# A change to a kernel

A Trainium2 kernel in raw Bass. Each change is traced through the code before it is run; then its result is given, and at the end why.

## The inputs

From the reference program:

~~~python
D_MODEL = 1024
BATCH = 1
SEQ = 512
DEPTH = 2
DEC_BATCH = 8
DEC_SEQ = 1
PAST_LEN = 2048
PAGE_SIZE = 128
N_A_LAYERS = DEPTH // 2
N_B_LAYERS = DEPTH - N_A_LAYERS
GROUP_CH = 16
N_GROUPS = D_MODEL // GROUP_CH
STATE_P = 64
DT_MIN = 0.001
DT_MAX = 0.1
N_HEADS = 16
HEAD_NOPE = 64
HEAD_ROPE = 32
HEAD_V = 64
KV_RANK = 256
Q_RANK = 384
ROPE_BASE = 10000.0
Q_BLOCK = 128
D_FF = 2816
FFN_RES = 0.5
EPS = 1e-6
NEG_BIG = -1e30
kernel_name = "yoco_s5_mla_macaron_step"
~~~

The reference program's inputs, by name, type and shape:

~~~text
x_prompt: float32 [1, 512, 1024]
x_sample: float32 [8, 1, 1024]
state_s5_re: float32 [1, 8, 64, 64]
state_s5_im: float32 [1, 8, 64, 64]
cache_ckv: float32 [160, 128, 256]
cache_kpe: float32 [160, 128, 32]
page_table: int32 [8, 16]
ffn_norm: float32 [2, 2, 1024]
ffn_w_gate: float32 [2, 2, 1024, 2816]
ffn_w_up: float32 [2, 2, 1024, 2816]
ffn_w_down: float32 [2, 2, 2816, 1024]
mix_norm: float32 [2, 1024]
s5_a_re: float32 [1, 64, 64]
s5_a_im: float32 [1, 64, 64]
s5_log_dt: float32 [1, 64]
s5_b_re: float32 [1, 64, 64, 16]
s5_b_im: float32 [1, 64, 64, 16]
s5_c_re: float32 [1, 64, 16, 64]
s5_c_im: float32 [1, 64, 16, 64]
s5_d: float32 [1, 1024]
s5_w_glu_v: float32 [1, 1024, 1024]
s5_w_glu_g: float32 [1, 1024, 1024]
mla_w_dq: float32 [1, 1024, 384]
mla_q_norm: float32 [1, 384]
mla_w_uq: float32 [1, 384, 16, 96]
mla_qn_norm: float32 [1, 64]
mla_qr_norm: float32 [1, 32]
mla_w_o: float32 [1, 1024, 1024]
kv_in_norm: float32 [1024]
kv_w_dkv: float32 [1024, 288]
kv_c_norm: float32 [256]
kv_kpe_norm: float32 [32]
kv_w_uk: float32 [256, 16, 64]
kv_w_uv: float32 [256, 16, 64]
~~~

## The kernel

This version passes the check below. Parts that the changes do not touch are left out, as marked.

~~~python
import math
from contextlib import ExitStack
import numpy as np
import concourse.bass as bass
from concourse import mybir
# ... lines 6 to 11 stand in the diff
P = 128
D = 1024
KD = D // P
SEQ = 512
NB = 8
TOK = SEQ + NB
# ... lines 18 to 21 left out
HF = NF // 2
EPS = 1e-6
NG = 64
GC = 16
NS = 64
# ... lines 27 to 30 left out
QP = 4
NPAIR = NG // 2
NH = 16
DN = 64
DR = 32
DQ = DN + DR
DV = 64
R = 256
RT = R // P
QR = 384
QT = QR // P
# ... lines 42 to 46 left out
SCALE = float(DQ) ** -0.5
HP = 32
# ... lines 49 to 54 left out
C_ID, C_MASK, C_ROT, C_BD = 0, 128, 256, 384
C_COS, C_SIN = 512, 512 + TOK
C_ST = C_SIN + TOK
C_PAR = C_ST + 64
C_IND = C_PAR + 2
C_INR = C_IND + HP + 2 * (NH // 2 - 1)
C_S32 = C_INR + HP + 4 * (NH // 4 - 1)
# ... lines 62 to 69 stand in the diff
XQ = 48
INV2PI = 1.0 / (2.0 * math.pi)
MAGIC = 12582912.0
TWO_PI = (6.28125, 0.0019350051879882812, 3.01991598e-07)
# ... lines 74 to 100 left out
class Slots:
# ... lines 102 to 104 left out
        self.at = {}
    def add(self, name, nk, dmas=1):
        self.at.setdefault(name, len(self.nk))
        self.nk.append(nk)
        self.dmas.append(dmas)
    def arrived(self, n):
        return 16 * sum(self.dmas[m] for m in range(n % 2, n + 1, 2))
def plan():
    s = Slots()
    def ffn(name):
        for _ in range(2 * NF):
            s.add(name, KD)
        for _ in range(2 * KD):
            s.add(name + "d", HF)
    ffn("ffn00")
    for _ in range(2 * KD):
        s.add("glu", KD)
    ffn("ffn01")
    s.add("kv", KD)
    s.add("kv", KD)
    s.add("kv", KD, 4)
    ffn("ffn10")
    for _ in range(QT):
# ... lines 128 to 135 stand in the diff
    return s
class Chain:
    def __init__(self, eng, sem):
        self.eng, self.sem, self.n = eng, sem, 0
    def __call__(self, ins):
        self.n = self.n + 1
        ins.then_inc(self.sem, 1)
        self.eng.wait_ge(self.sem, self.n)
def yoco_step(nc, inp, out):
    slots = plan()
    total = len(slots.nk)
    at = slots.at
    ctx = ExitStack()
    with ctx:
        def take(scope, *tensors):
            return [scope.enter_context(nc.sbuf_tensor(*t)) for t in tensors]
        def sem(name):
            return ctx.enter_context(nc.semaphore(name))
# ... lines 154 to 157 left out
        xh, xl = take(ctx, ("xh", [P, KD, TOK], F32R), ("xl", [P, KD, TOK], F32R))
        x, sq, ta, tb, cst, gain, cT, kpT, ones, epsc, sd, rstd, rstc, rbc = take(
# ... lines 160 to 163 left out
        raw = take(ctx, *[(f"raw{j}", [P, HF * P], F32) for j in range(2)])
# ... lines 165 to 190 left out
        with ExitStack() as s:
            qlat, qpe, snew = take(s, ("qlat", [P, RT, NB, HP], F32), ("qpe", [P, NB, 4, HP], F32),
                                   ("snew", [NB, NB, HP], F32))
            with ExitStack() as m:
                qq, chh, chl = take(m, ("qq", [P, NQT, TOK], F32), ("chh", [P, RT, TOK], F32R),
                                    ("chl", [P, RT, TOK], F32R))
                with ExitStack() as a:
                    cqf, cqh, cql, qsq, uk, ukT = take(
# ... lines 199 to 208 stand in the diff
                    ("cbT", [P, RT, PAST], F32), ("kbT", [P, 4, P], F32), ("mb", [P, NB], F32), ("nmb", [P, NB], F32),
                    ("lb", [P, NB], F32), ("pb", [P, KB], F32), ("pbT", [P, NQ, P], F32), ("ob", [P, NB, R], F32),
                    ("mrow", [NB, NQ, HP], F32), ("lrow", [NB, NQ, HP], F32), ("grow1", [NB, HP], F32),
                    ("nrow", [NB, HP], F32), ("trow", [NB, HP], F32), ("own_s", [NB, HP], F32), ("own_w", [NB, NB, HP], F32))
        ps = ctx.enter_context(nc.psum_tensor("ps", [P, 8, 512], F32))
        xsm = tb[:, 0, 0:2 * NPAIR * NB].rearrange("p (r n b) -> p r n b", r=2, n=NPAIR)
        nwt, wsel = (tb[:, i, 0:NB * HP].rearrange("p (b h) -> p b h", b=NB) for i in range(2))
        def prm(j, n=1):
            src, j = (cT[0:NG].rearrange("p r t -> p (r t)"), j) if j < 16 else (kpT[0:NG, :], j - 16)
# ... lines 218 to 223 left out
        ident = cst[:, C_ID:C_ID + P]
        cosT, sinT = cst[:, C_COS:C_COS + TOK], cst[:, C_SIN:C_SIN + TOK]
        w_in = [sem("w_in0"), sem("w_in1")]
        w_hi, w_lo, w_used = sem("w_hi"), sem("w_lo"), sem("w_used")
        x_in = [sem(f"x_in{j}") for j in range(5)]
        c_in, g_in, p_in, g_zero, filled = sem("c_in"), sem("g_in"), sem("p_in"), sem("g_zero"), sem("filled")
        id_in, gf_in, x_free = sem("ident_in"), sem("ffn_gain_in"), sem("x_free")
        g_tr, g_rdy, x_tr, x_upd, sq_rdy, ss_done = (sem(n) for n in ("g_tr", "g_rdy", "x_tr", "x_upd", "sq_rdy", "ss_done"))
        std_rdy, rstd_rdy, rb_rdy = sem("std_rdy"), sem("rstd_rdy"), sem("rb_rdy")
        xn_rdy, xh_rdy, xl_rdy = sem("xn_rdy"), sem("xh_rdy"), sem("xl_rdy")
        f_sig, f_g, f_u, f_t, f_h, f_hi, f_lo, g_sig = (sem(n) for n in ("f_sig", "f_g", "f_u", "f_t", "f_h", "f_hi", "f_lo", "g_sig"))
        m_zero, d_o2, t_in, s_cz, s_ue, s_uz = sem("mla_zero"), sem("dec_o_head"), sem("trig_in"), sem("s5_ct_zero"), sem("s5_u_blocks"), sem("s5_u_zero")
        s_cpi, s_lam = sem("s5_cp_im"), sem("s5_lam_done")
        dch, ach, gch = sem("dch"), sem("ach"), sem("gch")
        pa, pd, pe_p = sem("par_act"), sem("par_dve"), sem("par_pe")
        s_in, s_tr, s_u, s_z, s_be, s_mu, s_e, s_ev, s_bb, s_bp, s_wb, s_x, s_xe = (sem("s5_" + n) for n in (
            "in", "tr", "u", "zero", "be", "mu", "lam", "lam_sb", "bb", "bp", "wb", "x", "x_sb"))
        s_sn, s_cp, s_ctp, s_ct, s_kp, s_k, s_yp, s_y1, s_y2, s_y3, s_y4 = (sem("s5_" + n) for n in (
            "sample", "cp", "ct_ps", "ct", "k_ps", "k", "y_ps", "y", "y_sq", "y_arg", "y_sig"))
# ... lines 243 to 254 stand in the diff
                                      "logw", "w", "w_norm", "w_ps", "lat_ps", "fin", "of", "oh", "ol"))
        y_tr, y_sb, y_out = sem("y_tr"), sem("y_sb"), sem("y_out")
        UPD = {"load": 0, "ffn00": 8, "glu": 16, "ffn01": 24, "ffn10": 32, "wo": 40, "ffn11": 48}
        SQ = {"load": 0, "ffn00": 8, "glu": 16, "ffn01": 24, "c": 32, "kp": 34, "ffn10": 35, "dq": 43, "wo": 46}
        HID = {"ffn00": 0, "ffn01": NF, "ffn10": 2 * NF, "ffn11": 3 * NF}
        NORM = {"ffn00": 1, "s5": 2, "ffn01": 3, "kv": 4, "ckv": 5, "mla": 6, "dq": 7, "ffn11": 8}
        GEN = {"ffn00": 0, "glu": 8, "ffn01": 16, "kv": 24, "ffn10": 32, "mla": 40, "ffn11": XQ + QT}
        GAIN = {"ffn00": G_FFN[0][0], "s5": G_MIX[0], "ffn01": G_FFN[0][1], "kv": G_KV, "ffn10": G_FFN[1][0],
                "mla": G_MIX[1], "ffn11": G_FFN[1][1]}
        NEXT = {"ffn01": "kv", "ffn10": "mla"}
        XN = {"glu": 0, "dq": KD}
# ... lines 266 to 272 stand in the diff
            return ps[0:rows, b:b + 2, 0:HALF]
        def pieces(cuts, size=QTR):
            got = []
            for t in range(-(-TOK // size)):
                a, e = t * size, min(t * size + size, TOK)
                for n, (lo, hi) in enumerate(cuts):
# ... lines 279 to 281 left out
        HALVES, SPLIT = pieces([(0, HALF), (HALF, TOK)]), pieces([(0, SEQ), (SEQ, TOK)])
        def query_cols(par):
            def part(first, width, at_):
                def of_(buf, as_read=False):
                    rows = buf[par][:, 0:QT * 4 * DQ].rearrange("p (k m) -> p k m", k=QT)
                    if as_read:
# ... lines 288 to 294 stand in the diff
                         for g in range(first, past)]
                if free is not None:
                    eng.wait_ge(*free)
                for g, page in zip(range(first, past), found):
# ... lines 299 to 304 stand in the diff
            nb = NCH // NBK
            def advance(dst, src, k, w):
                both = [tmp[:, i, 0:2 * n * w].rearrange("p (r n b) -> p r n b", r=2, n=n) for i in range(2)]
                for i in range(2):
                    got = tt(both[i], mu[:, k, 2 * i:2 * i + 2, lo:hi].unsqueeze(3).to_broadcast([P, 2, n, w]),
                             src[:, i:i + 1, :, :].to_broadcast([P, 2, n, w]), ALU.mult)
# ... lines 311 to 325 left out
        def _(sp):
            sp.dma_start(xsin[:, :], inp["x_sample"][:, 0, :]).then_inc(x_in[4], 16)
# ... lines 328 to 334 left out
            def ffn(name):
                b, (l, h) = at[name], LAYER[name]
                par = b % 2
                gate = inp["ffn_w_gate"][l, h].rearrange("(k p) f -> p k f", p=P)
                up = inp["ffn_w_up"][l, h].rearrange("(k p) f -> p k f", p=P)
                down = inp["ffn_w_down"][l, h].rearrange("(k p) f -> p k f", p=P)
# ... lines 341 to 364 left out
            for r, nm_ in enumerate(("re", "im")):
                sp.dma_start(bnat[:, r, :, :], inp[f"s5_b_{nm_}"][0].rearrange("(n h) p c -> (h p) n c", h=2)).then_inc(s_in, 16)
                sp.dma_start(cz[:, r, :, :], inp[f"s5_c_{nm_}"][0].rearrange("(t g) c p -> (g c) t p", g=8)).then_inc(s_in, 16)
# ... lines 368 to 377 left out
            sp.wait_ge(w_lo, KV + 1)
            for j in range(4):
                sp.dma_start(raw[(KV + 2) % 2][:, 0:KD * P].rearrange("p (k r m) -> p k r m", k=KD, r=4)[:, :, j, :],
                             dkv[:, :, R:R + DR]).then_inc(w_in[(KV + 2) % 2], 16)
            ffn("ffn10")
            dq = inp["mla_w_dq"][0].rearrange("(k p) f -> p k f", p=P)
            for j in range(QT):
                load(DQ0 + j, (DQ0 + j) % 2, dq[:, :, j * P:j * P + P], KD)
            uq = inp["mla_w_uq"][0].rearrange("(k p) h d -> p k (h d)", p=P)
            for j in range(2):
                load(UQ0 + j, (UQ0 + j) % 2, uq[:, :, j * 4 * DQ:(j + 1) * 4 * DQ], QT, 4 * DQ)
            sp.wait_ge(w_used, DQ0)
            sp.dma_start(uk[:, :, :], inp["kv_w_uk"].rearrange("(t p) h d -> p t (h d)", p=P)).then_inc(l_in, 16)
            for j in range(2, NH // 4):
# ... lines 392 to 408 stand in the diff
            sp.wait_ge(d_pt, 16)
            pages = page_loader(sp, d_in, 0, SP_PG)
            pages(0, 0, (a_ol, NH // 2))
            pages(1, 1)
            sp.dma_start(uv[:, :, :], uvd).then_inc(d_uv, 16)
            with sp.Fori(1, NB // 2) as i:
# ... lines 415 to 420 left out
            sp.wait_ge(y_sb, KD // 2)
            sp.dma_start(out[0][0].rearrange("(t p) d -> p t d", p=P)[:, :, 0:512], yo[:, :, 0:512]).then_inc(y_out, 16)
            sp.dma_start(out[1][:, 0, 0:512], yso[:, 0:512]).then_inc(y_out, 16)
            sp.wait_ge(y_sb, KD)
            sp.dma_start(out[0][0].rearrange("(t p) d -> p t d", p=P)[:, :, 512:1024], yo[:, :, 512:1024]).then_inc(y_out, 16)
            sp.dma_start(out[1][:, 0, 512:1024], yso[:, 512:1024]).then_inc(y_out, 16)
            sp.wait_ge(y_out, 64)
            sp.wait_ge(k_out, 64)
            sp.wait_ge(s_fo, 96)
        @block.scalar
        def _(act):
# ... lines 432 to 449 left out
            def his(n, width=None):
                hi(n, n % 2, width)
# ... lines 452 to 457 left out
            def hi_loop(n0, i, step, size):
                par_ = n0 % 2
# ... lines 460 to 467 left out
            def std(tick, width, n):
# ... lines 469 to 487 left out
            def ffn(name):
# ... lines 489 to 529 left out
                def updated(d, tick, par_, upd):
# ... lines 531 to 533 left out
                    src = x[:, d, :] if isinstance(d, int) else x[:, bass.ds(d, 1), :].rearrange("p a t -> p (a t)")
# ... lines 535 to 595 left out
            def out_matrices(t):
# ... lines 597 to 599 left out
                src = ps[0:NS, 3:8, :].rearrange("p b (k q h c) -> p (b k) q h c", k=4, q=QP, h=2)
                for h in range(2):
                    rows = slice(NS * h, NS * h + NS)
# ... lines 603 to 664 left out
            for i in range(NQT):
                g, m = divmod(i, 3)
                if m == 2:
                    act.wait_ge(w_used, UQ0 + g + 1)
                else:
                    act.wait_ge(q_p, 2 * g + m + 1)
                if i >= 2:
                    act.wait_ge(q_ss, i - 1)
                tile = NH // 2 + g if m == 2 else 2 * g + m
                run(halves(qq[:, tile, :]), banks(2 * (i % 2)), ACT.Copy)
                run(halves(qsq[:, i % 2, :]), banks(2 * (i % 2)), ACT.Square).then_inc(q_ev, 1)
# ... lines 676 to 679 left out
            act.wait_ge(q_ss, NQT)
            run(sd[:, 0:QTR], ps[:, 4, 0:QTR], ACT.Sqrt, bias=epsc[:, 0:1]).then_inc(q_sd, 1)
            for i in range(NH // 2):
                act.wait_ge(l_tr, i + 1)
                run(ukT[:, i, :, :], ps[:, i % 2, 0:RT * P].rearrange("p (t m) -> p t m", t=RT), ACT.Copy).then_inc(l_ev, 1)
            act.wait_ge(l_q, 1)
            act.wait_ge(m_zero, 1)
            for h in range(2):
                for r in range(RT):
                    last = run(qlat[:, r, :, h:NH:2], ps[:, 2 + h, r * NH // 2 * NB:(r + 1) * NH // 2 * NB].rearrange("p (i b) -> p b i", b=NB), ACT.Copy)
# ... lines 690 to 739 stand in the diff
                    if q < 8:
                        run(cbT[:, q // 4, (q % 4) * 512:(q % 4) * 512 + 512], ps[:, q % 2, :], ACT.Copy).then_inc(d_ta, 1)
                    else:
                        run(kbT[:, :, :], ps[:, 0, :].rearrange("p (g k) -> p g k", g=4), ACT.Copy).then_inc(d_ta, 1)
            turned(0)
            for b in range(NB):
# ... lines 746 to 748 left out
                run(pb[:, :], ps[:, 2 + b % 2, :], ACT.Exp, bias=nmb[:, b:b + 1], scale=SCALE, accum_out=lb[:, b:b + 1]).then_inc(d_e, 1)
                act.wait_ge(d_o, b + 1)
                run(ob[:, b, :], ps[:, 5 + b % 2, 0:R], ACT.Copy).then_inc(d_oe, 1)
                if b + 1 < NB:
                    turned(b + 1)
            act.wait_ge(d_w, 1)
            run(mrow[:, :, :], mrow[:, :, :], ACT.Exp, scale=SCALE)
            run(nrow[:, :], nrow[:, :], ACT.Exp, scale=SCALE).then_inc(d_we, 1)
            act.wait_ge(d_of, 1)
            run(xh[:, :, SEQ:TOK], of[:, :, :], ACT.Copy).then_inc(d_oh, 1)
            his(WO0 + 1)
            for d in range(KD):
                if d < KD - 1:
                    his(WO0 + d + 2)
                else:
                    high_freed("ffn11", "wo")
                    act.wait_ge(x_upd, UPD["wo"] + KD)
                    high("ffn11", d)
                square(SQ["wo"] + d, (SQ["wo"] + d) % 2, x[:, d, :], (x_upd, UPD["wo"] + d + 1))
            ffn("ffn11")
        @block.vector
        def _(dve):
            own = Chain(dve, dch)
            V = nc.vector
            tt, stt, ts, copy = V.tensor_tensor, V.scalar_tensor_tensor, V.tensor_scalar, V.tensor_copy
            def lo(n, par_, width=None):
# ... lines 775 to 778 left out
                tt(wl[par_][:, 0:size], raw[par_][:, 0:size], wh[par_][:, 0:size], ALU.subtract).then_inc(w_lo, 1)
            def los(n, width=None):
                lo(n, n % 2, width)
            def los_q(n):
# ... lines 783 to 785 left out
                last.then_inc(w_lo, 1)
            def lo_loop(n0, i, step, size):
                par_ = n0 % 2
# ... lines 789 to 936 left out
            def blocks(t):
                if t >= 2:
                    dve.wait_ge(s_x, t - 1)
                for q in range(QP):
                    rows = slice(32 * q, 32 * q + 32)
# ... lines 942 to 948 left out
            for t in range(KD):
# ... lines 950 to 955 left out
                q0, q1 = (pr[:, r, 0:2 * NS].rearrange("p (r s) -> p r s", r=2) for r in range(2))
# ... lines 957 to 1070 left out
            for k in range(RT):
                dve.wait_ge(k_ch, k + 1)
                tt(chl[:, k, :], cT[:, k, :], chh[:, k, :], ALU.subtract).then_inc(k_cl, 1)
# ... lines 1074 to 1078 left out
            dve.wait_ge(q_sd, 1)
            V.reciprocal(rstc[:, 0:QTR], sd[:, 0:QTR]).then_inc(q_rs, 1)
            def rope(n):
                tile = Q_ORDER[n]
                dve.wait_ge(q_n, n + 1)
                if n >= 1:
                    dve.wait_ge(q_rdy, n)
                tt(ta[:, 0, :], qq[:, tile, :], cosT, ALU.mult)
                dve.wait_ge(q_rot, n + 1)
                own(tt(halves(tb[:, 0, :]), halves(sinT), banks(2 * (n % 2)), ALU.mult))
                tt(qq[:, tile, :], ta[:, 0, :], tb[:, 0, :], ALU.add).then_inc(q_rdy, 1)
            for n, tile in enumerate(Q_ORDER):
                dve.wait_ge(q_rb, n + 1)
                gq = G_QR if n < NH // 4 else G_QN
                stt(halves(qq[:, tile, :]), halves(qq[:, tile, :]), gain[:, gq:gq + 1], banks(4 + 2 * (n % 2)), ALU.mult, ALU.mult).then_inc(q_n, 1)
                if 1 <= n <= NH // 4:
                    rope(n - 1)
            dve.wait_ge(m_zero, 1)
# ... lines 1097 to 1164 stand in the diff
                    copy(cbT[:, q // 4, (q % 4) * 512:(q % 4) * 512 + 512], ps[:, q % 2, :]).then_inc(d_td, 1)
            turned(0)
            for b in range(NB):
                dve.wait_ge(d_s, b + 1)
                own(V.tensor_reduce(mb[:, b:b + 1], ps[:, 2 + b % 2, :], AX.X, ALU.max))
                ts(nmb[:, b:b + 1], mb[:, b:b + 1], -SCALE, None, ALU.mult).then_inc(d_m, 1)
# ... lines 1171 to 1173 left out
                copy(pbT[:, :, :], ps[:, 4, :].rearrange("p (m q) -> p m q", m=NQ)).then_inc(d_pe, 1)
# ... lines 1175 to 1186 left out
            tt(mrow[:, :, :], mrow[:, :, :], grow1[:, :].unsqueeze(1).to_broadcast([NB, NQ, HP]), ALU.subtract).then_inc(d_w, 1)
# ... lines 1188 to 1208 left out
            dve.wait_ge(d_o2, 1)
            for h in range(2):
                last = copy(of[DV * h:DV * h + DV, :, :],
                            ps[DV * h:DV * h + DV, 0, 0:NH * NB].rearrange("p (n b h) -> p n b h", n=NH // 2, b=NB)[:, :, :, h])
            last.then_inc(d_of, 1)
            dve.wait_ge(d_oh, 1)
            tt(xl[:, :, SEQ:TOK], of[:, :, :], xh[:, :, SEQ:TOK], ALU.subtract).then_inc(d_ol, 1)
            los(WO0 + 1)
            for d in range(KD):
                if d < KD - 1:
                    los(WO0 + d + 2)
                else:
                    dve.wait_ge(x_upd, UPD["wo"] + d)
                    for k in range(KD - 1):
                        low("ffn11", k, GEN["ffn11"] + k)
                dve.wait_ge(w_used, WO0 + d + 1)
                tt(halves(x[:, d, :]), halves(x[:, d, :]), banks(2 * (d % 2)), ALU.add).then_inc(x_upd, 1)
            dve.wait_ge(x_upd, UPD["wo"] + KD)
# ... lines 1227 to 1229 left out
        def _(pe):
            mm = nc.tensor.matmul
            def product(n, par_, nk, srcs, bank, width=P, ready=None, first=True, last=True, free=False, each=None):
                h_, l_, k0 = srcs
                pe.wait_ge(w_lo, n + 1)
# ... lines 1235 to 1248 left out
            X = (xh, xl, 0)
            def turn(dst, src, rows=P):
                return nc.tensor.transpose(dst, src, ident[0:rows, 0:rows])
# ... lines 1252 to 1281 left out
            def ffn(name):
                b, F, U, S, G = at[name], HID[name], UPD[name], SQ.get(name), GEN[name]
# ... lines 1284 to 1322 left out
                def down(d, n, j, prev=None):
# ... lines 1324 to 1437 left out
            def turn_out(t):
# ... lines 1439 to 1445 left out
                for k in range(2 * L + 4):
                    j, r = divmod(k, 2)
                    if j == 0:
                        src = cz[:, r, t, :]
                    elif j <= L:
                        src = cp[:, t % 2, r, (j - 1) * NS:j * NS]
                    else:
                        src = bz[:, t, r, :]
# ... lines 1454 to 1535 left out
            def mean_squares(i):
                g, m = divmod(i, 3)
                at_ = C_INR + 4 * (NH // 4 - 1 - g) if m == 2 else C_IND + 2 * (NH // 2 - 1 - 2 * g - m)
# ... lines 1539 to 1565 left out
            for n, tile in enumerate(Q_ORDER):
                if n >= 2:
                    pe.wait_ge(q_n, n - 1)
# ... lines 1569 to 1574 left out
                got.then_inc(q_rb, 1)
                if 1 <= n <= NH // 4:
                    rotated(n - 1)
            pe.wait_ge(q_n, NQT)
            pe.wait_ge(q_rdy, NH // 4)
            for r in range(RT):
                for i in range(NH // 2):
                    c = (r * (NH // 2) + i) * NB
                    for h in range(2):
                        got = mm(ps[:, 2 + h, c:c + NB], ukT[DN * h:DN * h + DN, i, r, :], qq[DN * h:DN * h + DN, i, SEQ:TOK],
                                 start=True, stop=True, skip_group_check=True)
# ... lines 1586 to 1588 left out
            for r in range(RT):
                mm(ps[0:NB, 3, 0:NB * HP], cT[:, r, SEQ:TOK], qlat[:, r, :, :].rearrange("p b h -> p (b h)"), start=r == 0, stop=False)
            got = mm(ps[0:NB, 3, 0:NB * HP], kpT[0:DR, SEQ:TOK], qpe[0:DR, :, 0, :], start=False, stop=True)
# ... lines 1592 to 1665 stand in the diff
                pe.wait_ge(d_kin[j], (b // 2 + 1) * 2 * 16 * (NPG - SP_PG))
                for q in range(9):
                    before = (5 if q % 2 == 0 else 4) * b + q // 2
                    if before:
                        pe.wait_ge(d_td if q % 2 else d_ta, before)
                    for s in range(4):
                        if q < 8:
                            src = cb[:, j, 4 * (q % 4) + s, (q // 4) * P:(q // 4) * P + P]
                        else:
                            src = kb[:, j, 4 * s:4 * s + 4, :].rearrange("p g e -> p (g e)")
# ... lines 1676 to 1739 left out
        def _(pool):
            own = Chain(pool, gch)
            G = nc.gpsimd
# ... lines 1743 to 1746 left out
            rows = [(0, 32, inp["ffn_norm"].rearrange("l s (k p) -> (l s k) p", p=P)),
# ... lines 1748 to 1791 left out
            for r in range(2):
                for h in range(2):
                    rows = slice(NS * h, NS * h + NS)
# ... lines 1795 to 1823 left out
            T(sn[:, :, :, :], sn[:, :, :, :], xsm[:, :, :, :], ALU.add).then_inc(s_sn, 1)
            pool.wait_ge(s_sn, 2)
            G.memset(ct[:, :, :, :, :], 0.0)
            G.memset(bt[:, :, :, :], 0.0).then_inc(s_cz, 1)
# ... lines 1828 to 1840 left out
            pool.dma_start(out[7][0].rearrange("(t p) r -> p t r", p=P), cko[:, :, R:R + DR]).then_inc(k_out, 16)
            pool.dma_start(out[8][:, 0, :], cks[:, 0:R]).then_inc(k_out, 16)
            pool.dma_start(out[9][:, 0, :], cks[:, R:R + DR]).then_inc(k_out, 16)
# ... lines 1844 to 1855 stand in the diff
            with_pages(1, 1)
            with pool.Fori(1, NB // 2) as i:
                for j in range(2):
# ... lines 1859 to 1866 left out
def kernel(**inputs):
# ... lines 1868 to 1872 left out
    inp = {name: nc.dram_tensor(name, a.shape, mybir.dt.from_np(a.dtype), kind="ExternalInput").ap()
# ... lines 1874 to 1878 left out
~~~

## The check

Each version is built for the chip and then run in the instruction-level simulator with its race detector on. The run must end, and the outputs must be finite and agree with the reference within bounds. A version can fail by a data race, a semaphore race, a deadlock, NaN or inf, wrong values, a read of memory that it has not written, or a refusal by the build. The simulator fills memory that was never written with NaN and refuses most reads of bytes that still belong to an earlier tile.

## Change 1, to the kernel above

~~~diff
--- before.py
+++ after.py
@@ -6,6 +6,7 @@
 F32 = mybir.dt.float32
 F32R = mybir.dt.float32r
 I32 = mybir.dt.int32
+BF16 = mybir.dt.bfloat16
 ALU = mybir.AluOpType
 ACT = mybir.ActivationFunctionType
 AX = mybir.AxisListType
@@ -62,8 +63,9 @@
 C_E4 = C_S32 + HP
 C_COLS = C_E4 + NQ
 C_GRP, C_ALL = C_COLS, C_COLS + D
-S_AT = [(0, 0), (0, P), (1, 0), (2, 0)]
-S_STEPS = [(3,), (2,), (1, 0)]
+S_STEPS = (3, 2, 1, 0)
+T_STEPS = ((0, (0,)), (512, (1,)), (896, (2, 3)))
+Q_POS = (0, 2, 1, 3)
 NQT = 3 * NH // 4
 Q_ORDER = [NH // 2 + g for g in range(NH // 4)] + list(range(NH // 2))
 NSS = len(S_STEPS)
@@ -128,8 +130,8 @@
         s.add("dq", KD)
     for _ in range(NH // 4):
         s.add("uq", 3 * QT)
-    for _ in range(NH // 2):
-        s.add("pair", 2 * RT, 2)
+    for _ in range(NH // 4):
+        s.add("quad", 4 * RT, 2)
     for _ in range(KD):
         s.add("wo", KD)
     ffn("ffn11")
@@ -199,10 +201,10 @@
                         a, ("cqf", [P, QT, TOK], F32), ("cqh", [P, QT, TOK], F32R), ("cql", [P, QT, TOK], F32R),
                         ("qsq", [P, 2, TOK], F32), ("uk", [P, RT, NH * DN], F32), ("ukT", [P, NH // 2, RT, P], F32))
                 with ExitStack() as a:
-                    qs, kk, vv, pp, pT, mx, nm, sm, rs = take(
-                        a, ("qs", [DQ, 2, SEQ], F32), ("kk", [DQ, 4, SEQ], F32), ("vv", [P, 2, 4, P], F32),
-                        ("pp", [P, 2, 4, SEQ], F32), ("pT", [P, 2, 10 * P], F32), ("mx", [P, 4], F32),
-                        ("nm", [P, 2, 4], F32), ("sm", [P, 2, 4], F32), ("rs", [P, 2, 4], F32))
+                    kk, vv, pp, pT, maskb, identb, mx, nm, sm, rs = take(
+                        a, ("kk", [P, 2, SEQ], F32), ("vv", [P, 2, 4, 2 * P], F32), ("pp", [P, 2, 10 * P], F32),
+                        ("pT", [P, 2, 10 * P], F32), ("maskb", [P, P], BF16), ("identb", [P, P], BF16),
+                        ("mx", [P, 2, 4, 2], F32), ("nm", [P, 2, 4, 2], F32), ("sm", [P, 2, 4, 2], F32), ("rs", [P, 2, 4, 2], F32))
             with ExitStack() as m:
                 uv, cb, kb, cbT, kbT, mb, nmb, lb, pb, pbT, ob, mrow, lrow, grow1, nrow, trow, own_s, own_w = take(
                     m, ("uv", [P, RT, NH * DV], F32), ("cb", [P, 2, NPG, R], F32), ("kb", [P, 2, NPG, DR], F32),
@@ -243,12 +245,12 @@
         s_fp, s_fe, s_fo = sem("s5_fin_ps"), sem("s5_fin"), sem("s5_fin_out")
         k_ev, k_n, k_rot, k_rdy, k_ch, k_cl, k_op, k_oe, k_out = (sem("kv_" + n) for n in (
             "copied", "norm", "rot", "rdy", "hi", "lo", "out_ps", "out_sb", "out"))
-        q_c, q_p, q_ev, q_ss, q_sd, q_rs, q_rb, q_n, q_rot, q_rdy, a_qd = (sem("q_" + n) for n in (
-            "down", "tile", "copied", "ss", "std", "rstd", "rb", "norm", "rot", "rdy", "att_dve"))
+        q_c, q_p, q_ev, q_ss, q_sd, q_rs, q_rb, q_n, q_rot, q_rdy = (sem("q_" + n) for n in (
+            "down", "tile", "copied", "ss", "std", "rstd", "rb", "norm", "rot", "rdy"))
         l_in, l_tr, l_ev, l_q, l_qe, l_pe, l_s, l_rdy = (sem("lat_" + n) for n in (
             "in", "tr", "ev", "q", "q_sb", "qpe", "snew", "rdy"))
-        a_k, a_ke, a_ve, a_qs, a_s, a_m, a_e, a_p, a_t, a_te, a_to, a_o, a_oh, a_ol, a_kp = (sem("att_" + n) for n in (
-            "k", "k_sb", "v_sb", "qs", "s", "max", "exp", "p", "tr", "tr_a", "tr_d", "o", "oh", "ol", "kpe"))
+        a_k, a_ke, a_v, a_ve, a_mk, a_s, a_m, a_e, a_p, a_t, a_te, a_to, a_o, a_oh, a_ol = (sem("att_" + n) for n in (
+            "k", "k_sb", "v", "v_sb", "mask", "s", "max", "exp", "p", "tr", "tr_a", "tr_d", "o", "oh", "ol"))
         d_in, d_kin = [sem("dec_in0"), sem("dec_in1")], [sem("dec_kin0"), sem("dec_kin1")]
         d_uv, d_pt, d_t, d_ta, d_td, d_s, d_m, d_e, d_pt2, d_pe, d_o, d_oe, d_rt, d_w, d_we, d_ws, d_wp, d_l, d_fin, d_of, d_oh, d_ol = (
             sem("dec_" + n) for n in ("uv", "pt", "tr", "tr_a", "tr_d", "s", "max", "exp", "p_tr", "p_sb", "o", "o_sb", "rows",
@@ -266,7 +268,7 @@
         XF = {"glu": 0, "kv": KD - 1, "wo": 2 * (KD - 1)}
         LAYER = {"ffn00": (0, 0), "ffn01": (0, 1), "ffn10": (1, 0), "ffn11": (1, 1)}
         KV = at["kv"]
-        DQ0, UQ0, PR0, WO0 = at["dq"], at["uq"], at["pair"], at["wo"]
+        DQ0, UQ0, PR0, WO0 = at["dq"], at["uq"], at["quad"], at["wo"]
         def halves(ap):
             return ap.rearrange("p (h t) -> p h t", h=2)
         def banks(b, rows=P):
@@ -288,7 +290,14 @@
                         return rows.rearrange("p k (h d) -> p k h d", d=DQ)[:, :, :, first:first + width]
                     return rows[:, :, at_:at_ + 4 * width].rearrange("p k (h d) -> p k h d", d=width)
                 return of_
-            return part(0, DN, 0), part(DN, DR, 4 * DN)
+            def rotary(b):
+                def of_(buf, as_read=False):
+                    rows = buf[par][:, 0:QT * 4 * DQ].rearrange("p (k m) -> p k m", k=QT)
+                    if as_read:
+                        return rows.rearrange("p k (a b d) -> p k a b d", a=2, b=2)[:, :, :, b, DN:DQ]
+                    return rows[:, :, 4 * DN + 2 * b * DR:4 * DN + 2 * (b + 1) * DR].rearrange("p k (a d) -> p k a d", a=2)
+                return of_
+            return part(0, DN, 0), rotary(0), rotary(1)
         def page_loader(eng, arrived, first, past):
             def pages(b, j, free=None):
                 found = [eng.value_load(pt[0:1, bass.ds(b * NPG + g, 1)], min_val=0, max_val=NPOOL - 1)
@@ -299,6 +308,13 @@
                     eng.dma_start(cb[:, j, g, :], inp["cache_ckv"][bass.ds(page, 1)].rearrange("a p r -> p (a r)")).then_inc(arrived[j], 16)
                     eng.dma_start(kb[:, j, g, :], inp["cache_kpe"][bass.ds(page, 1)].rearrange("a p r -> p (a r)")).then_inc(arrived[j], 16)
             return pages
+        def prob(i, h, t):
+            w = P * (t + 1)
+            if i % 2:
+                at_ = (1152, 896, 512, 0)[t]
+                return pp[:, h, at_:at_ + w]
+            buf, at_ = ((sq, 256), (sq, 0), (tb, 0), (ta, 0))[t]
+            return buf[:, h, at_:at_ + w]
         def chunk_scan(own, tt, tmp, lo, hi, done=None):
             n = hi - lo
             blk = xs[:, :, lo:hi, 1:NCH + 1].rearrange("p r n (b m) -> p r n b m", m=NBK)
@@ -392,17 +408,14 @@
                 load(UQ0 + j, (UQ0 + j) % 2, uq[:, :, j * 4 * DQ:(j + 1) * 4 * DQ], QT, 4 * DQ)
             ukd = inp["kv_w_uk"].rearrange("(t p) h d -> p t (h d)", p=P)
             uvd = inp["kv_w_uv"].rearrange("(t p) h d -> p t (h d)", p=P)
-            def load_pair(i, j):
-                n, par = i * 2 + (PR0 + j), (PR0 + j) % 2
+            def load_quad(q):
+                n, par = PR0 + q, (PR0 + q) % 2
                 sp.wait_ge(w_lo, n - 1)
-                for o, src in ((0, ukd), (RT, uvd)):
-                    sp.dma_start(raw[par][:, o * P:(o + RT) * P].rearrange("p (t m) -> p t m", m=P),
-                                 src[:, :, bass.ds((i * 2 + j) * P, P)]).then_inc(w_in[par], 16)
-            load_pair(0, 0)
-            load_pair(0, 1)
-            with sp.Fori(1, NH // 4) as i:
-                for j in range(2):
-                    load_pair(i, j)
+                for o, src in ((0, ukd), (2 * RT, uvd)):
+                    sp.dma_start(raw[par][:, o * P:(o + 2 * RT) * P].rearrange("p (t m) -> p t m", t=RT),
+                                 src[:, :, 2 * q * P:2 * (q + 1) * P]).then_inc(w_in[par], 16)
+            for q in range(NH // 4):
+                load_quad(q)
             wo = inp["mla_w_o"][0].rearrange("(k p) f -> p k f", p=P)
             for j in range(2):
                 load(WO0 + j, (WO0 + j) % 2, wo[:, :, j * P:j * P + P], KD)
@@ -690,50 +703,53 @@
             last.then_inc(l_qe, 1)
             act.wait_ge(l_s, 1)
             run(snew[:, :, :], ps[0:NB, 3, 0:NB * HP].rearrange("p (b h) -> p b h", b=NB), ACT.Copy).then_inc(l_rdy, 1)
-            for j in range(4):
-                last = run(kk[DN:DQ, j, :], kpT[DN:DQ, 0:SEQ], ACT.Copy)
-            last.then_inc(a_kp, 1)
-            def keys(i, j):
+            run(identb[:, :], ident, ACT.Copy)
+            run(maskb[:, :], cst[:, C_MASK:C_MASK + P], ACT.Copy).then_inc(a_mk, 1)
+            def keys(i):
                 act.wait_ge(a_k, i + 1)
-                if not (isinstance(i, int) and i < 2):
-                    act.wait_ge(a_s, (2 * i - 2) * NSS)
+                run(kk[:, i % 2, :], ps[:, 7, :], ACT.Copy).then_inc(a_ke, 1)
+            def softmax(i, n):
+                t = S_STEPS[n]
+                act.wait_ge(a_m, i * NSS + n + 1)
+                if i >= 2:
+                    act.wait_ge(a_t, 6 * (i - 1))
                 for h in range(2):
-                    last = run(kk[0:DN, 2 * j + h, :], ps[DN * h:DN * h + DN, 7, :], ACT.Copy)
-                last.then_inc(a_ke, 1)
-            def softmax(g, j):
-                if not (isinstance(g, int) and g < 2):
-                    act.wait_ge(a_t, g - 1)
-                for n, tiles in enumerate(S_STEPS):
-                    act.wait_ge(a_m, g * NSS + n + 1)
-                    for t in tiles:
-                        b, c = S_AT[t]
-                        last = run(pp[:, j, t, 0:P * (t + 1)], ps[:, b, c:c + P * (t + 1)], ACT.Exp,
-                                   bias=nm[:, j, t:t + 1], scale=SCALE, accum_out=sm[:, j, t:t + 1])
-                    last.then_inc(a_e, 1)
-            def probs(g, j):
-                act.wait_ge(a_t, g + 1)
-                if not (isinstance(g, int) and g < 2):
-                    act.wait_ge(a_o, g - 1)
-                run(pT[:, j, 0:512], ps[:, 3, :], ACT.Copy)
-                run(pT[:, j, 1024:1280], ps[:, 5, 0:256], ACT.Copy).then_inc(a_te, 1)
+                    last = run(prob(i, h, t), ps[:, 2 * (n % 2) + h, 0:P * (t + 1)], ACT.Exp,
+                               bias=nm[:, i % 2, t, h:h + 1], scale=SCALE, accum_out=sm[:, i % 2, t, h:h + 1])
+                last.then_inc(a_e, 1)
+            def probs(i, f):
+                h, s = divmod(f, 3)
+                c, blocks_ = T_STEPS[s]
+                act.wait_ge(a_t, i * 6 + f + 1)
+                if i >= 1:
+                    act.wait_ge(a_o, i)
+                w = sum(4 - b for b in blocks_) * P
+                run(pT[:, h, c:c + w], ps[:, 4 + f % 2, 0:w], ACT.Copy).then_inc(a_te, 1)
             def weighted(i):
-                act.wait_ge(a_o, i * 2 + 2)
-                run(xh[:, bass.ds(i, 1), 0:SEQ].rearrange("p a t -> p (a t)"), ps[:, 6, :], ACT.Copy).then_inc(a_oh, 1)
-            keys(0, 0)
+                act.wait_ge(a_o, i + 1)
+                run(xh[:, i, 0:SEQ], ps[:, 6, :], ACT.Copy).then_inc(a_oh, 1)
             his(PR0 + 1)
-            softmax(0, 0)
+            keys(0)
+            keys(1)
+            for n in range(NSS):
+                softmax(0, n)
             for i in range(NH // 2):
-                for j in range(2):
-                    g = 2 * i + j
-                    probs(g, j)
-                    if j == 0 and i + 1 < NH // 2:
-                        keys(i + 1, (i + 1) % 2)
-                    if j == 1 and i + 1 < NH // 2:
-                        his(PR0 + i + 2)
-                    if g + 1 < NH:
-                        softmax(g + 1, 1 - j)
-                    if j == 1:
-                        weighted(i)
+                more = i + 1 < NH // 2
+                if i % 2 == 0 and more:
+                    his(PR0 + i // 2 + 2)
+                if more:
+                    softmax(i + 1, 0)
+                probs(i, 0)
+                if more:
+                    softmax(i + 1, 1)
+                if i + 2 < NH // 2:
+                    keys(i + 2)
+                probs(i, 2)
+                if more:
+                    softmax(i + 1, 2)
+                    softmax(i + 1, 3)
+                probs(i, 4)
+                weighted(i)
             def turned(b):
                 for q in range(0, 9, 2):
                     act.wait_ge(d_t, b * 9 + (q + 1))
@@ -1097,68 +1113,68 @@
             dve.wait_ge(q_rdy, NH // 4)
             for k in range(4):
                 for h in range(4):
-                    last = copy(qpe[DR * k:DR * k + DR, :, k, h:NH:4], qq[DR * h:DR * h + DR, NH // 2:NQT, SEQ:TOK].rearrange("p g b -> p b g"))
+                    last = copy(qpe[DR * k:DR * k + DR, :, k, Q_POS[h]:NH:4], qq[DR * h:DR * h + DR, NH // 2:NQT, SEQ:TOK].rearrange("p g b -> p b g"))
             last.then_inc(l_pe, 1)
-            def query_rows(g):
-                if g % 2:
-                    copy(qs[0:DN, g % 2, :], qq[DN:P, g // 2, 0:SEQ])
-                last = copy(qs[DN:DQ, g % 2, :], qq[DR * (g % 4):DR * (g % 4) + DR, NH // 2 + g // 4, 0:SEQ])
-                last.then_inc(a_qd, 1)
-            def values(i, j):
-                dve.wait_ge(w_used, i + (PR0 + 1))
-                if not (isinstance(i, int) and i < 2):
-                    dve.wait_ge(a_o, 2 * i - 2)
-                copy(vv[:, j, :, :], ps[:, 7, :].rearrange("p (t m) -> p t m", t=4)).then_inc(a_ve, 1)
-            def maximum(g, j):
-                if not (isinstance(g, int) and g < 1):
-                    dve.wait_ge(a_m, g * NSS)
-                for n, tiles in enumerate(S_STEPS):
-                    dve.wait_ge(a_s, g * NSS + n + 1)
-                    for t in tiles:
-                        b, c = S_AT[t]
-                        last = V.tensor_reduce(mx[:, t:t + 1], ps[:, b, c:c + P * (t + 1)], AX.X, ALU.max)
-                    own(last)
-                    lo_, hi_ = min(tiles), max(tiles) + 1
-                    ts(nm[:, j, lo_:hi_], mx[:, lo_:hi_], -SCALE, None, ALU.mult).then_inc(a_m, 1)
-            def normalise(g, j):
-                dve.wait_ge(a_e, (g + 1) * NSS)
-                if not (isinstance(g, int) and g < 2):
-                    dve.wait_ge(a_p, g - 1)
-                own(V.reciprocal(rs[:, j, :], sm[:, j, :]))
-                for t in range(4):
-                    p_ = pp[:, j, t, 0:P * (t + 1)]
-                    last = ts(p_, p_, rs[:, j, t:t + 1], None, ALU.mult)
+            def values(q, part):
+                dve.wait_ge(a_v, 2 * q + part + 1)
+                if q >= 2:
+                    dve.wait_ge(a_o, 4 * (q // 2) - 2 if q % 2 == 0 else 4 * (q // 2))
+                copy(vv[:, q % 2, 2 * part:2 * part + 2, :], ps[:, 7, :].rearrange("p (t m) -> p t m", t=2)).then_inc(a_ve, 1)
+            def maximum(i, n):
+                t = S_STEPS[n]
+                step = i * NSS + n
+                dve.wait_ge(a_s, step + 1)
+                if step >= 1:
+                    dve.wait_ge(a_m, step)
+                own(V.tensor_reduce(mx[:, i % 2, t, :], ps[:, 2 * (n % 2):2 * (n % 2) + 2, 0:P * (t + 1)], AX.X, ALU.max))
+                ts(nm[:, i % 2, t, :], mx[:, i % 2, t, :], -SCALE, None, ALU.mult).then_inc(a_m, 1)
+            def normalise(i, n):
+                t = S_STEPS[n]
+                dve.wait_ge(a_e, i * NSS + n + 1)
+                own(V.reciprocal(rs[:, i % 2, t, :], sm[:, i % 2, t, :]))
+                for h in range(2):
+                    p_ = prob(i, h, t)
+                    last = ts(p_, p_, rs[:, i % 2, t, h:h + 1], None, ALU.mult)
                 last.then_inc(a_p, 1)
-            def probs(g, j):
-                dve.wait_ge(a_t, g + 1)
-                if not (isinstance(g, int) and g < 2):
-                    dve.wait_ge(a_o, g - 1)
-                copy(pT[:, j, 512:1024], ps[:, 4, :]).then_inc(a_to, 1)
-            dve.wait_ge(l_s, 1)
-            dve.wait_ge(q_n, NQT)
-            query_rows(0)
-            query_rows(1)
+            def probs(i, f):
+                h, s = divmod(f, 3)
+                c, blocks_ = T_STEPS[s]
+                dve.wait_ge(a_t, i * 6 + f + 1)
+                if i >= 1:
+                    dve.wait_ge(a_o, i)
+                w = sum(4 - b for b in blocks_) * P
+                copy(pT[:, h, c:c + w], ps[:, 4 + f % 2, 0:w]).then_inc(a_to, 1)
+            los(PR0 + 1)
             values(0, 0)
-            los(PR0 + 1)
+            values(0, 1)
             maximum(0, 0)
-            query_rows(2)
-            normalise(0, 0)
+            for n in range(1, NSS):
+                maximum(0, n)
+                normalise(0, n - 1)
+            normalise(0, NSS - 1)
             for i in range(NH // 2):
-                for j in range(2):
-                    g = 2 * i + j
-                    if g + 1 < NH:
-                        maximum(g + 1, 1 - j)
-                    if g + 3 < NH:
-                        query_rows(g + 3)
-                    probs(g, j)
-                    if j == 1 and i + 1 < NH // 2:
-                        los(PR0 + i + 2)
-                        values(i + 1, (i + 1) % 2)
-                    if g + 1 < NH:
-                        normalise(g + 1, 1 - j)
-                    if j == 1:
-                        dve.wait_ge(a_oh, i + 1)
-                        tt(xl[:, i, 0:SEQ], ps[:, 6, :], xh[:, i, 0:SEQ], ALU.subtract).then_inc(a_ol, 1)
+                more = i + 1 < NH // 2
+                if more:
+                    maximum(i + 1, 0)
+                probs(i, 1)
+                if i % 2 == 0 and more:
+                    los(PR0 + i // 2 + 2)
+                if more:
+                    maximum(i + 1, 1)
+                    normalise(i + 1, 0)
+                    maximum(i + 1, 2)
+                probs(i, 3)
+                if more:
+                    normalise(i + 1, 1)
+                    maximum(i + 1, 3)
+                    normalise(i + 1, 2)
+                if i + 2 < NH // 2:
+                    values(i // 2 + 1, i % 2)
+                if more:
+                    normalise(i + 1, 3)
+                probs(i, 5)
+                dve.wait_ge(a_oh, i + 1)
+                tt(xl[:, i, 0:SEQ], ps[:, 6, :], xh[:, i, 0:SEQ], ALU.subtract).then_inc(a_ol, 1)
             def turned(b):
                 for q in range(1, 9, 2):
                     dve.wait_ge(d_t, b * 9 + (q + 1))
@@ -1592,74 +1608,110 @@
             got.then_inc(l_s, 1)
             terms = ((wh, chh), (wh, chl), (wl, chh))
             def keys(i):
-                par_ = (PR0 + i) % 2
-                pe.wait_ge(w_lo, PR0 + i + 1)
+                q, par_ = i // 2, (PR0 + i // 2) % 2
+                pe.wait_ge(w_lo, PR0 + q + 1)
                 if i >= 1:
-                    pe.wait_ge(a_ve, i)
+                    pe.wait_ge(a_ke, i)
                 else:
                     pe.wait_ge(k_cl, RT)
+                if i >= 2:
+                    pe.wait_ge(a_ve, i)
                 for r in range(RT):
                     for m, (w, c) in enumerate(terms):
-                        got = mm(ps[:, 7, :], w[par_][:, r * P:r * P + P], c[:, r, 0:SEQ], start=r == 0 and m == 0, stop=r == RT - 1 and m == 2)
+                        at_ = 2 * r * P + (i % 2) * P
+                        got = mm(ps[:, 7, :], w[par_][:, at_:at_ + P], c[:, r, 0:SEQ], start=r == 0 and m == 0, stop=r == RT - 1 and m == 2)
                 got.then_inc(a_k, 1)
-            def values(i):
-                par_ = (PR0 + i) % 2
-                pe.wait_ge(a_ke, i + 1)
-                for t in range(4):
+            def values(q, part):
+                par_ = (PR0 + q) % 2
+                pe.wait_ge(a_ke, 2 * q + 1 + (part if q else 1))
+                if q == 0 and part == 1:
+                    pe.wait_ge(a_ve, 1)
+                for t in range(2):
+                    rows = slice((2 * part + t) * P, (2 * part + t + 1) * P)
                     for r in range(RT):
                         for m, (w, c) in enumerate(terms):
-                            got = mm(ps[:, 7, t * P:t * P + P], c[:, r, t * P:t * P + P], w[par_][:, (RT + r) * P:(RT + r) * P + P],
+                            at_ = (RT + r) * 2 * P
+                            got = mm(ps[:, 7, t * 2 * P:(t + 1) * 2 * P], c[:, r, rows], w[par_][:, at_:at_ + 2 * P],
                                      start=r == 0 and m == 0, stop=r == RT - 1 and m == 2, skip_group_check=True)
-                got.then_inc(w_used, 1)
-            def scores(g):
-                i, j = divmod(g, 2)
-                pe.wait_ge(a_qs, g // 2 + 1)
-                pe.wait_ge(a_qd, g + 1)
-                pe.wait_ge(a_ke, i + 1)
-                if g == 0:
-                    pe.wait_ge(a_kp, 1)
+                    if part == 1 and t == 1:
+                        got.then_inc(w_used, 1)
+                    elif t == 1:
+                        got.then_inc(a_v, 1)
+            def scores(i, n):
+                t = S_STEPS[n]
+                step, b = i * NSS + n, 2 * (n % 2)
+                if n == 0:
+                    pe.wait_ge(a_ke, i + 1)
+                if step == 0:
+                    pe.wait_ge(a_mk, 1)
                     pe.wait_ge(l_rdy, 1)
-                for n, tiles in enumerate(S_STEPS):
-                    if g >= 1:
-                        pe.wait_ge(a_e, (g - 1) * NSS + n + 1)
-                    for t in tiles:
-                        b, c = S_AT[t]
-                        mm(ps[:, b, c:c + P * (t + 1)], qs[:, j, t * P:t * P + P], kk[:, 2 * (i % 2) + j, 0:P * (t + 1)],
-                           start=True, stop=False, skip_group_check=True)
-                        got = mm(ps[:, b, c + P * t:c + P * (t + 1)], ident, cst[:, C_MASK:C_MASK + P], start=False, stop=True, skip_group_check=True)
-                    got.then_inc(a_s, 1)
-            T_AT = ((0, 0, 3, 0), (1, 1, 4, 0), (3, 3, 4, 384), (2, 2, 5, 0))
-            def turned_probs(g):
-                pe.wait_ge(a_p, g + 1)
-                if g >= 1:
-                    pe.wait_ge(a_te, g)
-                    pe.wait_ge(a_to, g)
-                for kb_, q0, b, c in T_AT:
-                    for q in range(q0, 4):
-                        got = turn(ps[:, b, c + (q - q0) * P:c + (q - q0 + 1) * P], pp[:, g % 2, q, kb_ * P:kb_ * P + P])
+                if step >= 2:
+                    pe.wait_ge(a_e, step - 1)
+                for h in range(2):
+                    rows = slice(DN * h, DN * h + DN)
+                    mm(ps[:, b + h, 0:P * (t + 1)], qq[rows, i, t * P:t * P + P], kk[rows, i % 2, 0:P * (t + 1)],
+                       start=True, stop=False, skip_group_check=True)
+                for h in range(2):
+                    r0 = DN * h + DR * (i % 2)
+                    mm(ps[:, b + h, 0:P * (t + 1)], qq[r0:r0 + DR, NH // 2 + i // 2, t * P:t * P + P], kpT[r0:r0 + DR, 0:P * (t + 1)],
+                       start=False, stop=False, skip_group_check=True)
+                for h in range(2):
+                    got = mm(ps[:, b + h, P * t:P * (t + 1)], identb[:, :], maskb[:, :], start=False, stop=True, skip_group_check=True)
+                got.then_inc(a_s, 1)
+            def turned_probs(i, f):
+                h, s = divmod(f, 3)
+                if f == 0:
+                    pe.wait_ge(a_p, (i + 1) * NSS)
+                before = i * 6 + f - 2
+                if before >= 0:
+                    pe.wait_ge(a_to if f % 2 else a_te, before // 2 + 1)
+                c = 0
+                for kb_ in T_STEPS[s][1]:
+                    for q in range(kb_, 4):
+                        got = turn(ps[:, 4 + f % 2, c:c + P], prob(i, h, q)[:, kb_ * P:kb_ * P + P])
+                        c = c + P
                 got.then_inc(a_t, 1)
-            def weighted(g):
-                i, j = divmod(g, 2)
-                pe.wait_ge(a_te, g + 1)
-                pe.wait_ge(a_to, g + 1)
-                pe.wait_ge(a_ve, i + 1)
-                if j == 0 and i >= 1:
+            def weighted(i):
+                pe.wait_ge(a_te, 3 * (i + 1))
+                pe.wait_ge(a_to, 3 * (i + 1))
+                pe.wait_ge(a_ve, 2 * (i // 2) + 2)
+                if i >= 1:
                     pe.wait_ge(a_ol, i)
-                for n, (kb_, q0, b, c) in enumerate(T_AT):
-                    got = mm(ps[DV * j:DV * j + DV, 6, q0 * P:SEQ], vv[:, i % 2, kb_, DV * j:DV * j + DV],
-                             pT[:, g % 2, (b - 3) * 512 + c:(b - 3) * 512 + c + (4 - q0) * P], start=n == 0, stop=n == 3, skip_group_check=True)
+                c = 0
+                for kb_ in range(4):
+                    for h in range(2):
+                        at_ = (i % 2) * P + DV * h
+                        got = mm(ps[DV * h:DV * h + DV, 6, kb_ * P:SEQ], vv[:, (i // 2) % 2, kb_, at_:at_ + DV],
+                                 pT[:, h, c:c + (4 - kb_) * P], start=kb_ == 0, stop=kb_ == 3, skip_group_check=True)
+                    c = c + (4 - kb_) * P
                 got.then_inc(a_o, 1)
             keys(0)
-            values(0)
-            scores(0)
-            for g in range(NH):
-                i, j = divmod(g, 2)
-                if g + 1 < NH:
-                    scores(g + 1)
-                turned_probs(g)
-                if i + 1 < NH // 2:
-                    values(i + 1) if j else keys(i + 1)
-                weighted(g)
+            keys(1)
+            values(0, 0)
+            values(0, 1)
+            for n in range(NSS):
+                scores(0, n)
+            for i in range(NH // 2):
+                more = i + 1 < NH // 2
+                if more:
+                    scores(i + 1, 0)
+                turned_probs(i, 0)
+                if more:
+                    scores(i + 1, 1)
+                turned_probs(i, 1)
+                if i + 2 < NH // 2:
+                    keys(i + 2)
+                if more:
+                    scores(i + 1, 2)
+                turned_probs(i, 2)
+                if more:
+                    scores(i + 1, 3)
+                turned_probs(i, 3)
+                if i + 2 < NH // 2:
+                    values(i // 2 + 1, i % 2)
+                turned_probs(i, 4)
+                turned_probs(i, 5)
+                weighted(i)
             def turned(b):
                 j = b % 2
                 pe.wait_ge(d_in[j], (b // 2 + 1) * 2 * 16 * SP_PG)
@@ -1844,12 +1896,6 @@
             pool.wait_ge(x_upd, UPD["ffn10"] + KD)
             G.memset(qlat[:, :, :, :], 0.0)
             G.memset(qpe[:, :, :, :], 0.0).then_inc(m_zero, 1)
-            pool.wait_ge(q_n, NQT)
-            pool.wait_ge(l_s, 1)
-            for g in range(0, NH, 2):
-                if g >= 2:
-                    pool.wait_ge(a_s, (g - 1) * NSS)
-                G.tensor_copy(qs[0:DN, 0, :], qq[0:DN, g // 2, 0:SEQ]).then_inc(a_qs, 1)
             pool.wait_ge(d_pt, 16)
             with_pages = page_loader(pool, d_kin, SP_PG, NPG)
             with_pages(0, 0, (a_ol, NH // 2))
~~~

### Trace

1. Hunks in order.
- `BF16` added; `S_STEPS` becomes four single steps; `T_STEPS`, `Q_POS` new.
- `plan`: 8 "pair" slots become 4 "quad" slots.
- SBUF: `qs` removed; `kk`, `vv`, `pp`, `mx/nm/sm/rs` reshaped; `maskb`, `identb` new.
- Semaphores: `a_qd`, `a_qs`, `a_kp` removed; `a_v`, `a_mk` added.
- `PR0 = at["quad"]`.
- `query_cols` returns three parts; rotary columns reordered to heads 0,2,1,3.
- `prob(i,h,t)`: odd i in `pp`, even i in `sq`, `tb`, `ta`.
- SP: `load_quad`, two DMAs per slot into `raw`.
- ACT: `identb`, `maskb`, `keys`, `softmax`, `probs`, `weighted`; banks 0-4, 6 and 7.
- DVE: `qpe` index; `values` waits on `a_v`; `maximum`, `normalise`, `probs`; waits on `l_s`, `q_n` dropped.
- PE: `keys`, `values`, `scores`, `turned_probs`, `weighted`, new order.
- Pool: `qs` copies removed with their waits on `q_n`, `l_s`, `a_s`.

2. Weight slots. A quad holds 4·RT·P = 1024 columns of `raw`, which has HF·P = 11·128 = 1408; it fits. Keys sit at `2*r*P + (i%2)*P`, which is 0..511. Values sit at `(RT+r)*2*P`, which is 512 and 768, matching `o = 2*RT`. `w_used` rises once per quad, in `values(q,1)`, for q = 0..3. ACT calls `his(PR0+1)`, then `his(PR0+2..PR0+4)` at i = 0, 2, 4 and `his(PR0+5)` at i = 6. WO0 = PR0+4, so PR0+5 = WO0+1. The later `his(WO0 + 1)` and `los(WO0 + 1)` are printed as unchanged, so slot WO0+1 would be converted twice. In the old code the last call was `his(PR0+i+2)` at i = 6, which is PR0+8 = WO0, so only the old code stopped at WO0. This is a count fault on `w_hi` and `w_lo`. It is met at i = 6 at the earliest.

3. The semaphore `a_v`: increments. In PE `values(q, part)` the branch sits inside `for t in range(2)`:
`if part == 1 and t == 1: got.then_inc(w_used, 1)`
`elif t == 1: got.then_inc(a_v, 1)`
- part 0, t 0: no increment.
- part 0, t 1: `a_v` +1.
- part 1, t 0: no increment.
- part 1, t 1: `w_used` +1 only.
So `a_v` rises once per quad. No other printed line increments it, and the name is new. PE calls `values(0,0)`, `values(0,1)`, then `values(i//2+1, i%2)` for i = 0..5, which covers (1,0) to (3,1). The final value of `a_v` is 4.

4. The semaphore `a_v`: waits. DVE `values(q, part)` has `dve.wait_ge(a_v, 2 * q + part + 1)`. The values needed are (0,0) → 1, (0,1) → 2, (1,0) → 3, up to (3,1) → 8. Can 8 be reached? The total from step 3 is 4, so waits of 5 and above can never pass. The first stall comes earlier and is followed by hand below.

5. The opening trips.
- PE `keys(0)` waits `w_lo ≥ PR0+1` and `k_cl`; gives `a_k` = 1. ACT `keys(0)` gives `a_ke` = 1.
- PE `keys(1)` waits `a_ke ≥ 1`; `a_k` = 2; ACT gives `a_ke` = 2.
- PE `values(0,0)` waits `a_ke ≥ 0+1+1 = 2`, which is met; `a_v` = 1.
- DVE, after `los(PR0+1)`, runs `values(0,0)`: `a_v ≥ 1` is met; `a_ve` = 1.
- PE `values(0,1)` waits `a_ve ≥ 1`, met; it increments `w_used`, and `a_v` stays 1.
- DVE `values(0,1)` waits `a_v ≥ 2` and stops there. `maximum(0,0)` stands behind it in the DVE stream.

6. Can PE reach the next increment of `a_v`? That increment is `values(1,0)`, in loop trip i = 0, after `turned_probs(0,3)`. Before it PE issues:
- `scores(0,0)`: waits `a_ke ≥ 1`, `a_mk`, `l_rdy`; passes, `a_s` = 1.
- `scores(0,1)`: step 1, no wait; `a_s` = 2.
- `scores(0,2)`: step 2, `pe.wait_ge(a_e, step - 1)`, so `a_e ≥ 1`.
`a_e` comes only from ACT `softmax(0,0)`, which has `act.wait_ge(a_m, i * NSS + n + 1)`, so `a_m ≥ 1`. `a_m` comes only from DVE `maximum(0,0)`, which is behind the blocked wait of step 5. The cycle is DVE (`a_v ≥ 2`) → PE `values(1,0)` → PE `scores(0,2)` (`a_e ≥ 1`) → ACT `softmax(0,0)` (`a_m ≥ 1`) → DVE. It holds on every schedule.

7. Does a race come before the stall? Accesses that can execute up to that point:
- Bank 7: `keys(1)` writes after `a_ke ≥ 1`, and `values(0,0)` after `a_ke ≥ 2`. `values(0,1)` writes after `a_ve ≥ 1`. Each reader waits on `a_k` or `a_v`. All four handoffs are ordered.
- Banks 0-3 in `scores(0,0)` and `scores(0,1)`: earlier readers include ACT copies into `ukT`, `qlat`, `snew`, and DVE's `rope`, which PE's wait on `q_rdy ≥ NH//4` covers. `pe.wait_ge(l_rdy, 1)` covers the `snew` read of bank 3, and `a_mk` follows it. The h = 0 and h = 1 row tiles go to different banks, `b + h`.
- `identb`, `maskb`, `kk` may alias the freed `cqf..ukT` scope. ACT writes them after `act.wait_ge(l_s, 1)`, and `l_s` follows the PE reads of `ukT`.
- `vv` is written by DVE, which lost `dve.wait_ge(l_s, 1)`. Its wait on `a_v ≥ 1` is met by a matmul issued after the `l_s` matmul. The Trainium skill, page "TensorE: Matmul & The Clock Gate", states that matmuls start and end in program order, so the `ukT` reads are over by then.
- `qq` read by `scores`: PE has already waited on `q_n ≥ NQT` and `q_rdy ≥ NH//4`.
- `kpT[r0:r0+DR]` for r0 = 0, 64 (32, 96 on odd i): the KV slot loads four copies (`r=4`), and the old code read rows DN:DQ. The lines that write `kpT` are left out.

8. Operand legality. In `scores`, both operands of each matmul start on the same partition, at 0, 32, 64 or 96, which the same page allows for tile positions. `identb` and `maskb` are both bf16 with an fp32 PSUM output. The widest output is 512 columns, one bank. `his(PR0+1)` uses the slot size from the plan. The consumers of `query_cols` are left out apart from `los_q`'s header, so the three-part return is not judged. SBUF: `pp` shrinks from 16 KiB to 10 KiB, `kk` from 8 to 4 KiB, `qs` goes, and `vv` grows by 4 KiB, so the scope gets smaller. The rotary matmul at r0 and the 64-row matmul accumulate into one bank from differing row tiles; whether the builder checks this is not shown.

9. Remaining places, unreached. `prob` on even i uses `sq[:, h, 0:384]`, `tb`, `ta` up to 512 columns. The offsets in `pp`, 0, 512, 896, 1152, end at 1280 and fit. `T_STEPS` widths 512, 384, 384 fill `pT` to 1280. `Q_POS` maps rotary row group h back to heads 0, 2, 1, 3, consistent with `rotary(b)`. The extra `his`/`los` of step 2 lies far past the stall.

10. Weighing. The `a_v` shortfall gives a cycle across DVE, PE and ACT in the first pair of heads, certain on every schedule. The doubled slot conversion would come later. No printed access before the stall is unordered, and a refusal by the build rests on lines not printed. The forecast is a deadlock, with DVE stuck at `a_v ≥ 2`.

Verdict before the run: it deadlocks (chance of passing: 2 in 100).

### Result

The version deadlocked.

~~~text
DeadlockException: Deadlock detected!
simulate(): machine quiescent with 56 timeline(s) still parked — deadlock:
  core 0 I-11336: parked on SemWait { wait: SyncWait { sync_type: semaphore, id: 213, ant_name: Some("att_exp"), wait_mode: sem_ge_imm, wait_value: Some(1), wait_reg: None }, receive_overhead_ns: 29 }
  core 0 I-16054: parked on SemWait { wait: SyncWait { sync_type: semaphore, id: 220, ant_name: Some("att_ol"), wait_mode: sem_ge_imm, wait_value: Some(8), wait_reg: None }, receive_overhead_ns: 8 }
  core 0 I-2315: parked on SemWait { wait: SyncWait { sync_type: semaphore, id: 212, ant_name: Some("att_max"), wait_mode: sem_ge_imm, wait_value: Some(1), wait_reg: None }, receive_overhead_ns: 8 }
[cut]
~~~

## Trying a fix

Steps 3 to 6 found it: the parked `att_exp` ≥ 1 is PE `scores(0,2)`, and `att_max` ≥ 1 is ACT `softmax(0,0)`; the cut message omits DVE's `a_v` ≥ 2. Part 1 signals `w_used`, so DVE must wait there. Step 2's extra conversion at i = 6 goes too.

~~~diff
--- before.py
+++ after.py
@@ -736,5 +736,5 @@
             for i in range(NH // 2):
                 more = i + 1 < NH // 2
-                if i % 2 == 0 and more:
+                if i % 2 == 0 and i + 2 < NH // 2:
                     his(PR0 + i // 2 + 2)
                 if more:
@@ -1117,5 +1117,8 @@
             last.then_inc(l_pe, 1)
             def values(q, part):
-                dve.wait_ge(a_v, 2 * q + part + 1)
+                if part:
+                    dve.wait_ge(w_used, PR0 + q + 1)
+                else:
+                    dve.wait_ge(a_v, q + 1)
                 if q >= 2:
                     dve.wait_ge(a_o, 4 * (q // 2) - 2 if q % 2 == 0 else 4 * (q // 2))
@@ -1158,5 +1161,5 @@
                     maximum(i + 1, 0)
                 probs(i, 1)
-                if i % 2 == 0 and more:
+                if i % 2 == 0 and i + 2 < NH // 2:
                     los(PR0 + i // 2 + 2)
                 if more:
~~~

Each part now waits on the semaphore its last matmul raises: `a_v` reaches 4, `w_used` reaches PR0 + 4. Conversions in the attention loop end at PR0 + 4 = WO0, so `his(WO0 + 1)` and `los(WO0 + 1)` run once each. No space changes. The main risk is a hidden fault in left-out lines, such as the tables that pair rotary row groups 0, 2, 1, 3 with heads in the query norm. A pass is more likely than not. Chance of passing: 72 in 100.

The patched version passed the check.

The run confirms that the new waits on `a_v` and `w_used` remove the cycle; the patched version was not run on a chip. This cures the fault. Ending the loop's conversions at i = 4 leaves slot WO0 + 1 to the calls after the loop, as in the kernel above. No run tested these two hunks alone. The forecast's worry about head tables was a guess at left-out lines.

## Why change 1 failed

The rule comes from the code: a wait may count only increments that can come without the waiter's own progress past that wait. The old DVE `values` needed one signal per pair, and the old PE `values` gave it on `w_used` after its last matmul. The change split the work into two parts with different signals but counted both on `a_v`. A chip would hang too, since the cycle holds on every schedule (not run).

The trace in hindsight. Steps 3 to 6 decided it. The count of `a_v` is read from the code and borne out by the repair.

The double conversion of step 2 lay past the stall, and its effect was not run. Step 2's `HF` = 11, step 5's passage through `his` and `los`, step 7's `kpT` rows and step 8's `query_cols` consumers rested on left-out lines; the patched version passes with all of these lines as they stand. The first run shows that the build accepts the change and that no race was reported before the stall. Step 8's doubt about differing row tiles in one bank is closed for the builder and simulator only, not for the chip.

To carry over. When a producer is split into parts that signal on different semaphores, list each branch's `then_inc` with real indices and compare the totals with every consumer wait. When a loop's slot count changes, check whether its last prefetch call repeats a call that follows the loop.
